# A change to a kernel

A Trainium2 kernel in Tile for eight cores. Each change is traced through the code before it is run; then its result is given, and at the end why.

## The inputs

From the reference program:

~~~python
D_MODEL = 1024
BATCH = 1
SEQ = 512
DEPTH = 2
S5_WIDTH = D_MODEL // 2
S5_GROUP = 16
S5_GROUPS = S5_WIDTH // S5_GROUP
S5_STATE = 64
DT_MIN = 1e-3
DT_MAX = 1e-1
SB_WIDTH = D_MODEL - S5_WIDTH
SB_HEAD_DIM = 64
SB_HEADS = SB_WIDTH // SB_HEAD_DIM
SB_BLOCK = 128
EVEN_IN = S5_WIDTH + 3 * SB_WIDTH
CONV_WIDTH = D_MODEL
CONV_SIZE = 31
FFN_HIDDEN = 4 * D_MODEL
N_EVEN = (DEPTH + 1) // 2
N_ODD = DEPTH // 2
DEEPNORM_ALPHA = (2 * DEPTH) ** 0.25
DEEPNORM_BETA = (8 * DEPTH) ** -0.25
LN_EPS = 1e-5
kernel_name = "s5_stickbreak_conformer_deepnorm_hybrid"
~~~

The reference program's inputs, by name, type and shape, before any split over the cores:

~~~text
x: bfloat16 [1, 512, 1024]
ln1_g: bfloat16 [2, 1024]
ln1_b: bfloat16 [2, 1024]
ln2_g: bfloat16 [2, 1024]
ln2_b: bfloat16 [2, 1024]
ffn_w1: bfloat16 [2, 1024, 4096]
ffn_b1: bfloat16 [2, 4096]
ffn_w2: bfloat16 [2, 4096, 1024]
ffn_b2: bfloat16 [2, 1024]
mix_w_in: bfloat16 [1, 1024, 2048]
mix_b_in: bfloat16 [1, 2048]
s5_lambda_re: bfloat16 [1, 32, 64]
s5_lambda_im: bfloat16 [1, 32, 64]
s5_log_dt: bfloat16 [1, 32]
s5_b_re: bfloat16 [1, 32, 64, 16]
s5_b_im: bfloat16 [1, 32, 64, 16]
s5_c_re: bfloat16 [1, 32, 16, 64]
s5_c_im: bfloat16 [1, 32, 16, 64]
s5_d: bfloat16 [1, 512]
s5_w_glu: bfloat16 [1, 512, 1024]
s5_b_glu: bfloat16 [1, 1024]
mix_w_out: bfloat16 [1, 1024, 1024]
mix_b_out: bfloat16 [1, 1024]
conv_w_pw1: bfloat16 [1, 1024, 2048]
conv_b_pw1: bfloat16 [1, 2048]
conv_w_dw: bfloat16 [1, 31, 1024]
conv_b_dw: bfloat16 [1, 1024]
conv_ln_g: bfloat16 [1, 1024]
conv_ln_b: bfloat16 [1, 1024]
conv_w_pw2: bfloat16 [1, 1024, 1024]
conv_b_pw2: bfloat16 [1, 1024]
~~~

## The kernel

This version passes the check below. Parts that the changes do not touch are left out, as marked.

~~~python
import math
import concourse.bass as bass
from concourse import mybir
BF = mybir.dt.bfloat16
F32 = mybir.dt.float32
A = mybir.AluOpType
AF = mybir.ActivationFunctionType
ALL = ("core_a", "core_b", "hbm")
GROUP = [list(range(8))]
D = 1024
S = 512
NCH = 2
CH = S // NCH
OWN = CH // 8
T = 4
NC4 = S // T
CC = CH // T
ALPHA = 4.0**0.25
EPS = 1e-5
CAP = 40.0
NEG = -30000.0
TAPS = 31
def input_shard_spec():
    return {
# ... lines 25 to 35 stand in the diff
        "s5_b_re": (None, ALL, None, None),
        "s5_b_im": (None, ALL, None, None),
        "s5_c_re": (None, ALL, None, None),
        "s5_c_im": (None, ALL, None, None),
        "s5_d": (None, ALL),
    }
def bcast_last(ap, n):
    shape = list(ap.shape)
    return ap.unsqueeze(len(shape)).to_broadcast(shape + [n])
def bcast_mid(ap, n):
    shape = list(ap.shape)
    return ap.unsqueeze(1).to_broadcast([shape[0], n] + shape[1:])
class Kernel:
    def __init__(self, tc, ins, outs, pool, psum):
        self.tc, self.nc, self.ins, self.out = tc, tc.nc, ins, outs[0]
        self.pool, self.psum = pool, psum
        self.pid = tc.nc.partition_id()
        self.n = 0
    def sb(self, shape, dt, name):
        self.n += 1
        return self.pool.tile(shape, dt, name=f"{name}_{self.n}", tag=f"{name}_{self.n}")
# ... lines 57 to 62 stand in the diff
    def loads(self):
        nc, ins, pid = self.nc, self.ins, self.pid
        dma = nc.sync.dma_start
        dma2 = nc.scalar.dma_start
# ... lines 67 to 100 stand in the diff
                dma2(
# ... lines 102 to 107 stand in the diff
            for g2 in range(2):
                dma2(
# ... lines 110 to 145 stand in the diff
            dma(out=w1[:], in_=ins["ffn_w1"][l].rearrange("(t p) c -> p t c", p=128))
            w2 = self.sb([128, 4, D], BF, "w2")
            dma(out=w2[:], in_=ins["ffn_w2"][l].rearrange("(t p) c -> p t c", p=128))
            self.w1.append(w1)
            self.w2.append(w2)
        ffn(0)
        self.w_pw1 = self.sb([128, 8, 256], BF, "wpw1")
        for k in range(2):
            dma(
# ... lines 155 to 162 stand in the diff
        self.ident = self.sb([128, 128], BF, "ident")
        nc.gpsimd.memset(self.ident[:], 0.0)
        nc.gpsimd.affine_select(
            out=self.ident[:], in_=self.ident[:], compare_op=A.not_equal, fill=1.0,
            base=0, pattern=[[-1, 128]], channel_multiplier=1,
        )
        self.negm = self.sb([128, 128], BF, "negm")
        nc.gpsimd.memset(self.negm[:], 0.0)
        nc.gpsimd.affine_select(
            out=self.negm[:], in_=self.negm[:], compare_op=A.is_gt, fill=NEG,
            base=0, pattern=[[1, 128]], channel_multiplier=-1,
        )
        self.ntri = self.sb([128, 128], BF, "ntri")
        nc.gpsimd.memset(self.ntri[:], -1.0)
        nc.gpsimd.affine_select(
            out=self.ntri[:], in_=self.ntri[:], compare_op=A.is_ge, fill=0.0,
            base=0, pattern=[[-1, 128]], channel_multiplier=1,
        )
        self.nones = self.sb([128, 128], BF, "nones")
# ... lines 182 to 205 stand in the diff
        tiny = lambda name, w=2: self.sb([128, w], F32, name)
# ... lines 207 to 217 stand in the diff
            ACT.activation(pw[:, g, :], self.mult[:, 129:134], AF.Exp, scale=a[:, g : g + 1])
        K = 135
        ang = self.sb([128, 2, 2, K], F32, "ang")
        rnd = self.sb([128, 2, 2, K], F32, "rnd")
        for c in range(2):
            for g in range(2):
                V.tensor_scalar(ang[:, c, g, :], self.mult[:], tt[:, g : g + 1], 0.25 * c, op0=A.mult, op1=A.add)
        MAGIC = 12582912.0
# ... lines 226 to 235 stand in the diff
        pim = self.sb([128, 2, 5], F32, "pim")
        V.tensor_tensor(pre[:], pw[:], self.cos[:, :, 129:134], op=A.mult)
        V.tensor_tensor(pim[:], pw[:], self.sin[:, :, 129:134], op=A.mult)
        e1, nre, s2 = tiny("e1"), tiny("nre"), tiny("s2")
        V.scalar_tensor_tensor(e1[:], pw[:, :, 1], 1.0, th[:], op0=A.add, op1=A.mult)
        V.tensor_tensor(nre[:], e1[:], self.cos[:, :, 130], op=A.mult)
        V.tensor_tensor(s2[:], self.sin[:, :, 134], self.sin[:, :, 134], op=A.mult)
        V.scalar_tensor_tensor(nre[:], s2[:], -2.0, nre[:], op0=A.mult, op1=A.add)
        nim = pim[:, :, 1]
        den, t0, t1, cfr, cfi = (tiny(x) for x in ("den", "t0", "t1", "cfr", "cfi"))
        V.tensor_tensor(t0[:], lre[:], lre[:], op=A.mult)
        V.tensor_tensor(t1[:], lim[:], lim[:], op=A.mult)
        V.tensor_tensor(den[:], t0[:], t1[:], op=A.add)
        V.reciprocal(den[:], den[:])
        V.tensor_tensor(t0[:], nre[:], lre[:], op=A.mult)
        V.tensor_tensor(t1[:], nim, lim[:], op=A.mult)
        V.tensor_tensor(cfr[:], t0[:], t1[:], op=A.add)
        V.tensor_tensor(cfr[:], cfr[:], den[:], op=A.mult)
        V.tensor_tensor(t0[:], nim, lre[:], op=A.mult)
        V.tensor_tensor(t1[:], nre[:], lim[:], op=A.mult)
        V.tensor_tensor(cfi[:], t0[:], t1[:], op=A.subtract)
        V.tensor_tensor(cfi[:], cfi[:], den[:], op=A.mult)
        q = [self.sb([128, 2, 4], F32, "q4") for _ in range(4)]
        fre, fim = self.sb([128, 2, 4], F32, "fre"), self.sb([128, 2, 4], F32, "fim")
        cr, ci = bcast_last(cfr[:], 4), bcast_last(cfi[:], 4)
        V.tensor_tensor(q[0][:], pre[:, :, 0:4], cr, op=A.mult)
        V.tensor_tensor(q[1][:], pim[:, :, 0:4], ci, op=A.mult)
        V.tensor_tensor(q[2][:], pre[:, :, 0:4], ci, op=A.mult)
        V.tensor_tensor(q[3][:], pim[:, :, 0:4], cr, op=A.mult)
        V.tensor_tensor(fre[:], q[0][:], q[1][:], op=A.subtract)
        V.tensor_tensor(fim[:], q[2][:], q[3][:], op=A.add)
# ... lines 267 to 273 stand in the diff
                V.tensor_tensor(m[k][:, gp], bcast_last(f[:, gp, :], 16), bcast_mid(b[:, gp, :], 4), op=A.mult)
        for k, op in ((0, A.subtract), (1, A.add)):
            for g2 in range(2):
                P = slice(64 * g2, 64 * g2 + 64)
                dst = self.ab[k][P].rearrange("p t (g c) -> p g t c", g=2)[:, :, :, 16 * g2 : 16 * g2 + 16]
                V.tensor_tensor(dst, m[2 * k][P], m[2 * k + 1][P], op=op)
        cT = vb[:, 32:96].rearrange("s (k g p) -> s k g p", k=2, g=2)
        mw = [self.sb([128, 2, 5, 16], F32, "mw") for _ in range(4)]
        npre, npim = self.sb([128, 2, 5], F32, "npre"), self.sb([128, 2, 5], F32, "npim")
        V.tensor_scalar(npre[:], pre[:], -1.0, None, op0=A.mult)
        V.tensor_scalar(npim[:], pim[:], -1.0, None, op0=A.mult)
        for k, (f, c) in enumerate(((pre, 0), (pim, 1), (npim, 0), (npre, 1))):
            for gp in range(2):
                V.tensor_tensor(mw[k][:, gp], bcast_last(f[:, gp, :], 16), bcast_mid(cT[:, c, gp, :], 5), op=A.mult)
        for k in range(2):
            for g2 in range(2):
                P = slice(64 * g2, 64 * g2 + 64)
                dst = self.wc[k][P].rearrange("p t (g c) -> p g t c", g=2)[:, :, :, 16 * g2 : 16 * g2 + 16]
                if k == 0:
                    V.tensor_tensor(dst, mw[0][P], mw[1][P], op=A.subtract)
                else:
                    V.tensor_tensor(dst, mw[2][P], mw[3][P], op=A.add)
        self.bT = self.sb([64, 4, 2, 2, 128], BF, "bT")
        for half in range(2):
            p = self.ps([64, 2, 2, 2, 128], BF)
            for t in range(2):
                for gp in range(2):
                    for k in range(2):
                        nc.tensor.transpose(
                            p[:, t, gp, k, :], self.ab[k][:, 2 * half + t, 64 * gp : 64 * gp + 64], self.ident[:]
                        )
            V.tensor_copy(self.bT[:, 2 * half : 2 * half + 2], p[:])
        pk = self.ps([64, 4, 64])
        for t in range(4):
            for i, (gp, k) in enumerate(((0, 0), (0, 1), (1, 0), (1, 1))):
# ... lines 309 to 314 left out
        self.kt = self.sb([64, 4, 64], BF, "kt")
        V.tensor_copy(self.kt[:, 1:4], pk[:, 1:4])
        V.scalar_tensor_tensor(
            self.kt[:, 0], self.ident[0:64, 0:64], vb[0:64, 3:4], pk[:, 0, :], op0=A.mult, op1=A.add
        )
        self.dec = self.sb([128, 2, 2, CC], F32, "dec")
        for k in range(2):
            V.tensor_copy(self.dec[:, k], bcast_last(pw[:, :, 4], CC))
        V.memset(self.dec[:, :, :, 0:1], 0.0)
        self.r4 = pw[:, :, 4]
        self.st = [self.sb([128, 2, 2, CC + 1], F32, "st") for _ in range(NCH)]
        V.memset(self.st[0][:, :, :, 0:1], 0.0)
    def conv_params(self):
# ... lines 328 to 336 stand in the diff
            inc = cc.remote_dma_broadcast_einops(dst, src, remote_sem=recv, repeat=pattern)
            cc.wait_inc(recv, inc, acquire=[dst])
    def alltoall(self, dst, src, c):
        with self.tc.collective(replica_groups=GROUP, shared_outs=[dst], sems=1, stream=f"c{c}") as cc:
# ... lines 341 to 354 stand in the diff
                nc.tensor.transpose(p[:, t, :], self.x_sb[c][:, st, 128 * t : 128 * t + 128], self.ident[:])
            dst = xT[:, :, 128 * st : 128 * st + 128]
            if st == 0:
                nc.vector.tensor_copy(dst, p[:])
            else:
                nc.scalar.copy(dst, p[:])
# ... lines 361 to 383 stand in the diff
        )
        self.xb[c] = xb
    def s5_scan(self, c):
        nc = self.nc
        V = nc.vector
        u4 = self.u[:, CH * c : CH * c + CH].rearrange("p (c j) -> p j c", j=T)
        pv = self.ps([128, 2, 2, CC])
        for k in range(2):
            for gp in range(2):
                for j in range(T):
# ... lines 394 to 397 left out
        o = 1 + CC * c
        C, Sn = self.ccv[:, :, o : o + CC], self.ssv[:, :, o : o + CC]
        m1 = self.tmp([128, 2, 2, CC], F32, "m1")
        m2 = self.tmp([128, 2, 2, CC], F32, "m2")
        for k in range(2):
            V.tensor_tensor(m1[:, k], pv[:, k], C, op=A.mult)
            V.tensor_tensor(m2[:, k], pv[:, 1 - k], Sn, op=A.mult)
        V.tensor_tensor(m1[:, 0], m1[:, 0], m2[:, 0], op=A.add)
        V.tensor_tensor(m1[:, 1], m1[:, 1], m2[:, 1], op=A.subtract)
        st = self.st[c]
        if c > 0:
            cr = self.tmp([128, 2, 2], F32, "cr")
            prev = self.st[c - 1][:, :, :, CC]
            V.tensor_copy(st[:, :, :, 0], prev)
            V.tensor_tensor(cr[:], prev, bcast_mid(self.r4, 2), op=A.mult)
            V.tensor_tensor(m1[:, :, :, 0], m1[:, :, :, 0], cr[:], op=A.add)
        sc = self.tmp([128, 2, 2, CC], F32, "sc")
        f = lambda t: t[:].rearrange("p k g c -> p (k g c)")
        V.tensor_tensor_scan(f(sc), f(self.dec), f(m1), 0.0, op0=A.mult, op1=A.add)
# ... lines 417 to 424 stand in the diff
            V.tensor_tensor(n2[:, k], s[:, 1 - k], Sn, op=A.mult)
        V.tensor_tensor(z[:, 0], n1[:, 0], n2[:, 0], op=A.subtract)
        V.tensor_tensor(z[:, 1], n1[:, 1], n2[:, 1], op=A.add)
        py = self.ps([64, CC, T])
        for j in range(T):
            seq = [(self.kt[:, j - i, :], u4[:, i, :]) for i in range(j + 1)]
            seq += [(self.wc[k][:, j + 1, 64 * gp : 64 * gp + 64], z[:, k, gp, :]) for k in range(2) for gp in range(2)]
# ... lines 432 to 448 stand in the diff
        nkb = 2 * c + 2
        q = self.q[:, CH * c : CH * c + CH]
        po = self.ps([128, CH])
        mm = lambda out, l, r, start: nc.tensor.matmul(out, lhsT=l, rhs=r, start=start, stop=True, skip_group_check=True)
        banks = []
        for b in range(nkb // 2):
            last = b == nkb // 2 - 1
            w = CH + 128 if last else 2 * CH
            z = self.ps([128, w])
            kb = 2 * b
            regs = [(kb, 0, z[:, 0:CH]), (kb + 1, 128, z[:, CH:w]) if last else (kb + 1, 0, z[:, CH:w])]
            for n, (kk, q0, reg) in enumerate(regs):
                mm(reg, self.k[:, 128 * kk : 128 * kk + 128], q[:, q0:], n == 0)
            if last:
                mm(z[:, 0:128], self.ident[:], self.negm[:], False)
# ... lines 464 to 471 stand in the diff
        spk = {}
        for z, w, regs, sp in banks:
            for n, (kk, q0, reg) in enumerate(regs):
                spk[kk] = (sp[:, 0:CH] if n == 0 else sp[:, CH:w], q0)
        first = True
        for z, w, regs, sp in banks:
            for n, (kk, q0, reg) in enumerate(regs):
                mm(reg, self.ntri[:], spk[kk][0], False)
                for k2 in range(kk + 1, nkb):
                    s2, o2 = spk[k2]
                    if o2 > q0:
                        mm(reg[:, o2 - q0 :], self.nones[:], s2, False)
# ... lines 484 to 510 stand in the diff
                for n, r in enumerate(rhs):
                    nc.tensor.matmul(
                        p[:, i, :], lhsT=lhs(n, 2 * d2 + i), rhs=r, start=(n == 0), stop=(n == len(rhs) - 1)
                    )
            dst = send[:, :, 2 * d2 : 2 * d2 + 2, :].rearrange("p s t a -> p t s a")
            src = p[:].rearrange("p t (s a) -> p t s a", a=OWN)
            if d2 % 2 == 0:
# ... lines 518 to 566 stand in the diff
        for m in range(4):
            p = self.ps([128, CH])
            for t in range(8):
# ... lines 570 to 576 stand in the diff
        )
    def conv_a(self, c, x):
        nc = self.nc
        V, ACT = nc.vector, nc.scalar
        pv, pg = self.ps([128, CH]), self.ps([128, CH])
        for t in range(8):
            nc.tensor.matmul(pg[:], lhsT=self.w_pw1[:, t, 128:256], rhs=x[:, t], start=(t == 0), stop=(t == 7))
# ... lines 584 to 631 stand in the diff
        for t in range(8):
            q = t // 2
# ... lines 634 to 640 stand in the diff
                out=self.out[0, CH * c : CH * c + CH, 256 * q : 256 * q + 256].rearrange("(r a) e -> a r e", a=OWN),
                in_=fa[32 * q : 32 * q + 32],
            )
# ... lines 644 to 685 stand in the diff
~~~

## The check

Each version is built for the chip and then run in the instruction-level simulator with its race detector on. The run must end, and the outputs must be finite and agree with the reference within bounds. A version can fail by a data race, a semaphore race, a deadlock, NaN or inf, wrong values, a read of memory that it has not written, or a refusal by the build. The simulator fills memory that was never written with NaN and refuses most reads of bytes that still belong to an earlier tile. Tile gives a tile its slot at its first write; tiles of one tag take their slots in the order in which the code first writes them, while other ready work may be reordered; a deadlock over slots is found when the kernel is built.

## Change 1, to the kernel above

~~~diff
--- before.py
+++ after.py
@@ -25,11 +25,8 @@
         "ffn_w1": (None, None, ALL),
         "ffn_b1": (None, ALL),
         "ffn_w2": (None, ALL, None),
-        "conv_w_pw2": (None, ALL, None),
         "conv_w_dw": (None, None, ALL),
         "conv_b_dw": (None, ALL),
-        "conv_ln_g": (None, ALL),
-        "conv_ln_b": (None, ALL),
         "s5_lambda_re": (None, ALL, None),
         "s5_lambda_im": (None, ALL, None),
         "s5_log_dt": (None, ALL),
@@ -57,6 +54,13 @@
     def tmp(self, shape, dt, name, bufs=2):
         self.n += 1
         return self.pool.tile(shape, dt, name=f"{name}_{self.n}", tag=name, bufs=bufs)
+    def after(self, late, early):
+        self.tc.add_manual_dep(
+            late.ins, early.ins.name,
+            mybir.DependencyInfo(mybir.DependencyClass.NoSync, mybir.DependencyReason.DATA), reason="table order",
+        )
+    def act(self, *args, **kw):
+        self.after(self.nc.scalar.activation(*args, **kw), self.table)
     def ps(self, shape, dt=F32):
         self.n += 1
         return self.psum.tile(shape, dt, name=f"ps_{self.n}", tag="ps")
@@ -67,34 +71,24 @@
         dma3 = nc.gpsimd.dma_start
         self.x_sb = [self.sb([128, 2, D], BF, "x") for _ in range(NCH)]
         x = ins["x"]
+        rows = lambda ap, n: ap.rearrange("(r c) -> r c", c=n)
+        sa, sb, sc = (self.sb([128, 128], BF, f"stage_{k}") for k in "abc")
+        for t in (sb, sa, sc):
+            nc.vector.memset(t[:], 0.0)
+        self.stage = (sa, sb, sc)
+        self.w_in = self.sb([128, 8, 4, 64], BF, "win")
+        w = ins["mix_w_in"]
         dma(out=self.x_sb[0][:], in_=x[0, 0:CH, :].rearrange("(t p) d -> p t d", p=128))
-        self.w_qu = self.sb([128, 8, 128], BF, "wqu")
-        self.w_kv = self.sb([128, 8, 128], BF, "wkv")
-        w = ins["mix_w_in"]
-        def wcol(off):
-            return w[0, :, bass.ds(pid * 64 + off, 64)].rearrange("(t p) c -> p t c", p=128)
-        dma(out=self.w_qu[:, :, 0:64], in_=wcol(512))
-        dma(out=self.w_qu[:, :, 64:128], in_=wcol(0))
-        dma(out=self.w_kv[:, :, 0:64], in_=wcol(1024))
-        dma(out=self.w_kv[:, :, 64:128], in_=wcol(1536))
+        for k in range(4):
+            dma(
+                out=self.w_in[:, :, k, :],
+                in_=w[0, :, bass.ds(pid * 64 + 512 * k, 64)].rearrange("(t p) c -> p t c", p=128),
+            )
         dma(out=self.x_sb[1][:], in_=x[0, CH:S, :].rearrange("(t p) d -> p t d", p=128))
-        sa = self.sb([128, 128], BF, "stage_a")
-        sb = self.sb([128, 128], BF, "stage_b")
-        nc.vector.memset(sa[:], 0.0)
-        nc.vector.memset(sb[:], 0.0)
-        rows = lambda ap, n: ap.rearrange("(r c) -> r c", c=n)
-        self.s5_dt_rows = None
-        dma3(out=sb[0:1, 0:64], in_=ins["mix_b_in"][0:1, bass.ds(pid * 64 + 512, 64)])
-        dma3(out=sb[0:1, 64:128], in_=ins["mix_b_in"][0:1, bass.ds(pid * 64, 64)])
-        dma3(out=sb[1:2, 0:64], in_=ins["mix_b_in"][0:1, bass.ds(pid * 64 + 1024, 64)])
-        dma3(out=sb[1:2, 64:128], in_=ins["mix_b_in"][0:1, bass.ds(pid * 64 + 1536, 64)])
         dma2(out=sb[4:6, :], in_=ins["s5_lambda_re"][0].rearrange("(a g) n -> a (g n)", g=2))
         dma2(out=sb[6:8, :], in_=ins["s5_lambda_im"][0].rearrange("(a g) n -> a (g n)", g=2))
         ld = ins["s5_log_dt"][0].rearrange("(a g) -> a g", g=2)
-        dma2(
-            out=sb[8:10, :].rearrange("a (g n) -> a g n", g=2),
-            in_=bcast_last(ld, 64),
-        )
+        dma2(out=sb[8:10, :].rearrange("a (g n) -> a g n", g=2), in_=bcast_last(ld, 64))
         dma2(out=sb[3:4, 0:64], in_=ins["s5_d"][0:1, :])
         for k, nm in enumerate(("s5_c_re", "s5_c_im")):
             for gp in range(2):
@@ -102,6 +96,10 @@
                     out=sb[32 + 32 * k + 16 * gp : 48 + 32 * k + 16 * gp, :].rearrange("p (g n) -> p g n", g=2),
                     in_=ins[nm][0, 2 * gp : 2 * gp + 2].rearrange("g p n -> p g n"),
                 )
+        dma3(
+            out=sb[0:2, :].rearrange("r (k c) -> r k c", k=2),
+            in_=ins["mix_b_in"][0].rearrange("(r k c) -> r k c", r=2, k=2)[:, :, bass.ds(pid * 64, 64)],
+        )
         self.b_re = self.sb([128, 2, 16], BF, "b_re")
         self.b_im = self.sb([128, 2, 16], BF, "b_im")
         for t, nm in ((self.b_re, "s5_b_re"), (self.b_im, "s5_b_im")):
@@ -110,36 +108,26 @@
                     out=t[64 * g2 : 64 * g2 + 64],
                     in_=ins[nm][0].rearrange("(a g) n p -> g n a p", g=2)[g2],
                 )
-        dma3(out=sb[2:3, 0:64], in_=ins["s5_b_glu"][0:1, bass.ds(pid * 64, 64)])
-        dma3(out=sb[2:3, 64:128], in_=ins["s5_b_glu"][0:1, bass.ds(pid * 64 + 512, 64)])
-        dma3(out=sb[96:127, :], in_=ins["conv_w_dw"][0])
-        def r8(dst, ap):
-            dma3(out=sa[dst : dst + 8, :], in_=rows(ap, 128))
-        r8(0, ins["mix_b_out"][0])
-        for l in range(2):
-            r8(8 + 32 * l, ins["ln1_g"][l])
-            r8(16 + 32 * l, ins["ln1_b"][l])
-            r8(24 + 32 * l, ins["ln2_g"][l])
-            r8(32 + 32 * l, ins["ln2_b"][l])
-            r8(72 + 8 * l, ins["ffn_b2"][l])
-            dma3(out=sa[96 + 4 * l : 100 + 4 * l, :], in_=rows(ins["ffn_b1"][l], 128))
-        r8(88, ins["conv_b_pw2"][0])
-        dma3(out=sa[104:105, :], in_=ins["conv_b_pw1"][0:1, bass.ds(pid * 128, 128)])
-        dma3(out=sa[105:106, :], in_=ins["conv_b_pw1"][0:1, bass.ds(pid * 128 + 1024, 128)])
+        two = lambda ap: ap.rearrange("l (r c) -> (l r) c", c=128)
+        dma3(out=sa[0:8, :], in_=rows(ins["mix_b_out"][0], 128))
+        for k, nm in enumerate(("ln1_g", "ln1_b", "ln2_g", "ln2_b", "ffn_b2")):
+            dma3(out=sa[8 + 16 * k : 24 + 16 * k, :], in_=two(ins[nm]))
+        dma3(out=sa[96:104, :], in_=two(ins["ffn_b1"]))
+        dma3(out=sa[88:96, :], in_=rows(ins["conv_b_pw2"][0], 128))
+        dma3(
+            out=sa[104:106, :],
+            in_=ins["conv_b_pw1"][0].rearrange("(k c) -> k c", k=2)[:, bass.ds(pid * 128, 128)],
+        )
         dma3(out=sa[106:107, :], in_=ins["conv_b_dw"][0:1, :])
-        dma3(out=sa[107:108, :], in_=ins["conv_ln_g"][0:1, :])
-        dma3(out=sa[108:109, :], in_=ins["conv_ln_b"][0:1, :])
-        self.stage = (sa, sb)
-        self.w_glu = self.sb([64, 8, 128], BF, "wglu")
-        wg = ins["s5_w_glu"]
-        for k in range(2):
-            dma(
-                out=self.w_glu[:, :, 64 * k : 64 * k + 64],
-                in_=wg[0, :, bass.ds(pid * 64 + 512 * k, 64)].rearrange("(r p) c -> p r c", p=64),
-            )
-        self.w_out = self.sb([128, D], BF, "wout")
-        dma(out=self.w_out[0:64, :], in_=ins["mix_w_out"][0, bass.ds(pid * 64, 64), :])
-        dma(out=self.w_out[64:128, :], in_=ins["mix_w_out"][0, bass.ds(pid * 64 + 512, 64), :])
+        dma3(out=sc[0:31, :], in_=ins["conv_w_dw"][0])
+        for k, nm in enumerate(("s5_b_glu", "conv_ln_g", "conv_ln_b")):
+            dma3(out=sc[32 + 8 * k : 40 + 8 * k, :], in_=rows(ins[nm][0], 128))
+        kt = lambda ap: ap.rearrange("(t p) c -> p t c", p=128)
+        self.w_glu = self.sb([128, 4, D], BF, "wglu")
+        dma(out=self.w_glu[:], in_=kt(ins["s5_w_glu"][0]))
+        self.w_out = self.sb([128, 8, D], BF, "wbig")
+        for k in range(2):
+            dma(out=self.w_out[:, 4 * k : 4 * k + 4], in_=kt(ins["mix_w_out"][0, 512 * k : 512 * k + 512]))
         self.w1, self.w2 = [], []
         def ffn(l):
             w1 = self.sb([128, 8, 512], BF, "w1")
@@ -155,8 +143,9 @@
                 out=self.w_pw1[:, :, 128 * k : 128 * k + 128],
                 in_=ins["conv_w_pw1"][0, :, bass.ds(pid * 128 + 1024 * k, 128)].rearrange("(t p) c -> p t c", p=128),
             )
-        self.w_pw2 = self.sb([128, D], BF, "wpw2")
-        dma(out=self.w_pw2[:], in_=ins["conv_w_pw2"][0])
+        self.w_pw2 = self.sb([128, 8, D], BF, "wbig")
+        for k in range(2):
+            dma(out=self.w_pw2[:, 4 * k : 4 * k + 4], in_=kt(ins["conv_w_pw2"][0, 512 * k : 512 * k + 512]))
         ffn(1)
     def constants(self):
         nc = self.nc
@@ -182,24 +171,20 @@
         nc.gpsimd.memset(self.nones[:], -1.0)
         self.avg = self.sb([128, 128], BF, "avg")
         nc.gpsimd.memset(self.avg[:], 1.0 / D)
-        self.eps = self.sb([128, 1], F32, "eps")
-        nc.gpsimd.memset(self.eps[:], EPS)
         self.mult = self.sb([128, 135], F32, "mult")
         nc.gpsimd.iota(self.mult[:, 0:129], pattern=[[T, 129]], base=-T, channel_multiplier=0,
                        allow_small_or_imprecise_dtypes=True)
         nc.gpsimd.iota(self.mult[:, 129:134], pattern=[[1, 5]], base=0, channel_multiplier=0,
                        allow_small_or_imprecise_dtypes=True)
         nc.gpsimd.memset(self.mult[:, 134:135], 0.5)
-    def vectors(self):
-        nc = self.nc
-        sa, sb = self.stage
-        self.va = self.sb([128, 128], F32, "va")
-        self.vb = self.sb([128, 128], F32, "vb")
-        for st, v in ((sb, self.vb), (sa, self.va)):
-            p = self.ps([128, 128], BF)
-            nc.tensor.transpose(p[:], st[:], self.ident[:])
-            nc.vector.tensor_copy(v[:], p[:])
-    def s5_params(self):
+    def vectors(self, k):
+        nc = self.nc
+        v = self.sb([128, 128], F32, "v" + "abc"[k])
+        p = self.ps([128, 128], BF)
+        nc.tensor.transpose(p[:], self.stage[k][:], self.ident[:])
+        nc.vector.tensor_copy(v[:], p[:])
+        return v
+    def s5_params_a(self):
         nc = self.nc
         V, ACT = nc.vector, nc.scalar
         vb = self.vb
@@ -207,11 +192,10 @@
         lre, lim, dt, a, tt = (tiny(x) for x in ("lre", "lim", "dt", "a", "tt"))
         V.tensor_scalar(lre[:], vb[:, 4:6], -1e-4, None, op0=A.min)
         V.tensor_copy(lim[:], vb[:, 6:8])
-        nc.scalar.preload_act_table_set("exp_and_others")
         ACT.activation(dt[:], vb[:, 8:10], AF.Exp)
         V.tensor_tensor(a[:], lre[:], dt[:], op=A.mult)
         V.scalar_tensor_tensor(tt[:], lim[:], 1.0 / (2 * math.pi), dt[:], op0=A.mult, op1=A.mult)
-        th, ex = tiny("th"), tiny("ex")
+        th = tiny("th")
         ACT.activation(th[:], a[:], AF.Tanh, scale=0.5)
         pw = self.sb([128, 2, 5], F32, "pw")
         for g in range(2):
@@ -226,10 +210,17 @@
         V.tensor_scalar(rnd[:], ang[:], MAGIC, MAGIC, op0=A.add, op1=A.subtract)
         V.tensor_tensor(ang[:], ang[:], rnd[:], op=A.subtract)
         trig = self.sb([128, 2, 2, K], F32, "trig")
-        nc.scalar.preload_act_table_set("trig_and_small")
-        ACT.activation(trig[:], ang[:], AF.Sin, scale=6.283185)
-        nc.scalar.preload_act_table_set("natural_log_exp_and_others")
+        sin = ACT.activation(trig[:], ang[:], AF.Sin, scale=6.283185)
+        self.table = nc.scalar.preload_act_table_set("natural_log_exp_and_others")
+        self.after(self.table, sin)
         self.sin, self.cos = trig[:, 0], trig[:, 1]
+        self.s5p = lre, lim, th, pw
+    def s5_params_b(self):
+        nc = self.nc
+        V = nc.vector
+        vb = self.vb
+        tiny = lambda name, w=2: self.sb([128, w], F32, name)
+        lre, lim, th, pw = self.s5p
         self.ccv = self.cos[:, :, 0:129]
         self.ssv = self.sin[:, :, 0:129]
         pre = self.sb([128, 2, 5], F32, "pre")
@@ -267,7 +258,7 @@
         self.ab = [self.sb([128, 4, 192], BF, "ab") for _ in range(2)]
         self.wc = [self.sb([128, 5, 192], BF, "wc") for _ in range(2)]
         for t in (*self.ab, *self.wc):
-            nc.gpsimd.memset(t[:], 0.0)
+            nc.vector.memset(t[:], 0.0)
         m = [self.sb([128, 2, 4, 16], F32, "m") for _ in range(4)]
         for k, (f, b) in enumerate(((fre, self.b_re), (fim, self.b_im), (fre, self.b_im), (fim, self.b_re))):
             for gp in range(2):
@@ -328,9 +319,9 @@
         nc = self.nc
         self.diag = self.sb([128, TAPS, 128], BF, "diag")
         for k in range(TAPS):
-            nc.gpsimd.tensor_scalar(self.diag[:, k, :], self.ident[:], self.vb[:, 96 + k : 97 + k], None, op0=A.mult)
+            nc.vector.tensor_scalar(self.diag[:, k, :], self.ident[:], self.vc[:, k : k + 1], None, op0=A.mult)
         self.hT = self.sb([128, TAPS - 1 + S], BF, "hT")
-        nc.gpsimd.memset(self.hT[:, 0 : TAPS - 1], 0.0)
+        nc.vector.memset(self.hT[:, 0 : TAPS - 1], 0.0)
     def allgather(self, dst, src, pattern, c):
         with self.tc.collective(replica_groups=GROUP, shared_outs=[dst], sems=1, stream=f"c{c}") as cc:
             (recv,) = cc.sems
@@ -341,14 +332,13 @@
             (recv,) = cc.sems
             inc = cc.remote_dma_broadcast_einops(dst, src, remote_sem=recv, rearrange="R p S f -> S p R f")
             cc.wait_inc(recv, inc, acquire=[dst])
-    def sigmoid(self, z, shape, P=slice(0, 128)):
-        ACT = self.nc.scalar
-        ACT.activation(z, z, AF.Exp, scale=-1.0)
-        ACT.activation(z, z, AF.Ln, bias=1.0)
-        ACT.activation(z, z, AF.Exp, scale=-1.0)
+    def sigmoid(self, z):
+        self.act(z, z, AF.Exp, scale=-1.0)
+        self.act(z, z, AF.Ln, bias=1.0)
+        self.act(z, z, AF.Exp, scale=-1.0)
     def project_in(self, c):
         nc = self.nc
-        xT = self.tmp([128, 8, CH], BF, "xa", 4)
+        xT = self.tmp([128, 8, CH], BF, f"xa{c}", 2)
         for st in range(2):
             p = self.ps([128, 8, 128], BF)
             for t in range(8):
@@ -361,23 +351,26 @@
         self.xT[c] = xT
         pa, pb = self.ps([128, CH]), self.ps([128, CH])
         for t in range(8):
-            nc.tensor.matmul(pa[:], lhsT=self.w_qu[:, t, :], rhs=xT[:, t, :], start=(t == 0), stop=(t == 7))
+            nc.tensor.matmul(pa[:], lhsT=self.w_in[:, t, 0:2, :], rhs=xT[:, t, :], start=(t == 0), stop=(t == 7))
         for t in range(8):
-            nc.tensor.matmul(pb[:], lhsT=self.w_kv[:, t, :], rhs=xT[:, t, :], start=(t == 0), stop=(t == 7))
+            nc.tensor.matmul(pb[:], lhsT=self.w_in[:, t, 2:4, :], rhs=xT[:, t, :], start=(t == 0), stop=(t == 7))
         vb = self.vb
         sl = slice(CH * c, CH * c + CH)
-        nc.vector.tensor_scalar(self.u[:, sl], pa[64:128, :], vb[64:128, 0:1], None, op0=A.add)
-        nc.vector.tensor_scalar(self.q[:, sl], pa[0:64, :], vb[0:64, 0:1], 0.125, op0=A.add, op1=A.mult)
-        nc.scalar.activation(self.k[:, sl], pb[0:64, :], AF.Identity, bias=vb[0:64, 1:2])
+        nc.vector.tensor_scalar(self.u[:, sl], pa[0:64, :], vb[0:64, 0:1], None, op0=A.add)
+        nc.vector.tensor_scalar(self.q[:, sl], pa[64:128, :], vb[64:128, 0:1], 0.125, op0=A.add, op1=A.mult)
+        self.act(self.k[:, sl], pb[0:64, :], AF.Identity, bias=vb[0:64, 1:2])
         vT = self.tmp([128, CH], BF, "vT")
-        nc.scalar.activation(vT[64:128, :], pb[64:128, :], AF.Identity, bias=vb[64:128, 1:2])
+        self.act(vT[64:128, :], pb[64:128, :], AF.Identity, bias=vb[64:128, 1:2])
         p = self.ps([128, 2, 64], BF)
         for i in range(2):
             nc.tensor.transpose(
                 p[:, i, :], vT[64:128, 128 * i : 128 * i + 128], self.ident[64:128, 64:128]
             )
         nc.vector.tensor_copy(self.v[:, 2 * c : 2 * c + 2, :], p[:])
-        xb = self.tmp([128, 8, OWN], F32, "xb", 4)
+    def residual_in(self, c):
+        nc = self.nc
+        xT = self.xT[c]
+        xb = self.tmp([128, 8, OWN], F32, f"xb{c}", 2)
         nc.vector.scalar_tensor_tensor(
             xb[:], xT[:, :, bass.ds(self.pid * OWN, OWN)], ALPHA,
             bcast_last(self.va[:, 0:8], OWN), op0=A.mult, op1=A.add,
@@ -417,8 +410,8 @@
         V.tensor_copy(st[:, :, :, 1:], sc[:])
         C, Sn = self.ccv[:, :, o - 1 : o - 1 + CC], self.ssv[:, :, o - 1 : o - 1 + CC]
         s = st[:, :, :, 0:CC]
-        n1 = self.tmp([128, 2, 2, CC], F32, "n1")
-        n2 = self.tmp([128, 2, 2, CC], F32, "n2")
+        n1 = self.tmp([128, 2, 2, CC], F32, "m1")
+        n2 = self.tmp([128, 2, 2, CC], F32, "m2")
         z = self.tmp([128, 2, 2, CC], BF, "z5")
         for k in range(2):
             V.tensor_tensor(n1[:, k], s[:, k], C, op=A.mult)
@@ -432,17 +425,13 @@
             for n, (l, r) in enumerate(seq):
                 nc.tensor.matmul(py[:, :, j], lhsT=l, rhs=r, start=(n == 0), stop=(n == len(seq) - 1))
         y = py[:].rearrange("p c j -> p (c j)")
-        g = self.tmp([64, CH], F32, "g")
-        nc.scalar.activation(g[:], y, AF.Square)
+        g = self.tmp([64, CH], F32, "g64")
+        self.act(g[:], y, AF.Square)
         V.tensor_scalar(g[:], g[:], 0.044715 * 1.5957691216057308, 1.5957691216057308, op0=A.mult, op1=A.add)
         V.tensor_tensor(g[:], g[:], y, op=A.mult)
         V.tensor_scalar(g[:], g[:], -CAP, None, op0=A.max)
-        self.sigmoid(g[:], None)
-        yg = self.tmp([64, CH], BF, "yg")
-        V.tensor_tensor(yg[:], g[:], y, op=A.mult)
-        ya = self.sb([64, 8, CH], BF, "ya")
-        self.allgather(ya[:], yg[:], "R p f -> S p R f", c)
-        self.ya[c] = ya
+        self.sigmoid(g[:])
+        V.tensor_tensor(self.mixT[c][0:64, :], g[:], y, op=A.mult)
     def attention(self, c):
         nc = self.nc
         V, ACT = nc.vector, nc.scalar
@@ -464,8 +453,8 @@
                 mm(z[:, CH:w], self.ident[:], self.negm[:], False)
             t = self.tmp([128, w], F32, "at")
             V.tensor_scalar(t[:], z[:], 30.0, None, op0=A.min)
-            ACT.activation(t[:], t[:], AF.Exp)
-            ACT.activation(t[:], t[:], AF.Ln, bias=1.0)
+            self.act(t[:], t[:], AF.Exp)
+            self.act(t[:], t[:], AF.Ln, bias=1.0)
             sp = self.tmp([128, w], BF, "sp")
             V.tensor_tensor(sp[:], t[:], z[:], op=A.max)
             banks.append((z, w, regs, sp))
@@ -484,27 +473,60 @@
                     else:
                         mm(reg, self.nones[:], s2, False)
             wt = self.tmp([128, w], BF, "wt")
-            ACT.activation(wt[:], z[:], AF.Exp)
+            self.act(wt[:], z[:], AF.Exp)
             for n, (kk, q0, reg) in enumerate(regs):
                 wk = wt[:, 0:CH] if n == 0 else wt[:, CH:w]
                 mm(po[64:128, q0:], self.v[:, kk, :], wk, first)
                 first = False
         V.tensor_copy(self.mixT[c][64:128, :], po[64:128, :])
-    def glu(self, c):
-        nc = self.nc
-        ya = self.ya[c]
-        p = self.ps([128, CH])
+    def exchange(self, c, t):
+        r = self.tmp([128, 8, OWN], BF, f"rm{c}", 1)
+        self.alltoall(r[:], t.rearrange("p (s a) -> p s a", a=OWN), c)
+        return r
+    def mix_out(self, c, r):
+        nc = self.nc
+        V = nc.vector
+        y = self.tmp([128, 4, OWN], BF, "gy")
+        at = self.tmp([128, 4, OWN], BF, "gat")
+        rr = r[:].rearrange("p (t k) a -> p k t a", k=2)
+        V.tensor_copy(y[0:64], rr[0:64, 0])
+        V.tensor_copy(y[64:128], rr[0:64, 1])
+        V.tensor_copy(at[0:64], rr[64:128, 0])
+        V.tensor_copy(at[64:128], rr[64:128, 1])
+        p = self.ps([128, 8, OWN])
+        for m in (4, 5, 6, 7, 0, 1, 2, 3):
+            for t in range(4):
+                nc.tensor.matmul(
+                    p[:, m], lhsT=self.w_glu[:, t, 128 * m : 128 * m + 128], rhs=y[:, t], start=(t == 0), stop=(t == 3)
+                )
+        g = self.tmp([128, 4, OWN], F32, "gg")
+        val = self.tmp([128, 4, OWN], F32, "gv")
+        b = bcast_last(self.vc[:, 32:40], OWN)
+        V.tensor_tensor(g[:], p[:, 4:8], b[:, 4:8], op=A.add)
+        V.tensor_scalar(g[:], g[:], -CAP, None, op0=A.max)
+        self.sigmoid(g[:])
+        V.tensor_tensor(val[:], p[:, 0:4], b[:, 0:4], op=A.add)
+        s5 = self.tmp([128, 4, OWN], BF, "gs")
+        V.tensor_tensor(s5[:], val[:], g[:], op=A.mult)
+        return self.own_matmul(self.w_out, [at[:, t] for t in range(4)] + [s5[:, t] for t in range(4)], (4, 5, 6, 7, 0, 1, 2, 3))
+    def own_matmul(self, w, rhs, order):
+        p = self.ps([128, 8, OWN])
+        for m in range(8):
+            for n, (k, r) in enumerate(zip(order, rhs)):
+                self.nc.tensor.matmul(
+                    p[:, m], lhsT=w[:, k, 128 * m : 128 * m + 128], rhs=r, start=(n == 0), stop=(n == 7)
+                )
+        return p
+    def collect(self, rx):
+        p = self.ps([128, 8, OWN])
         for r in range(8):
-            nc.tensor.matmul(p[:], lhsT=self.w_glu[:, r, :], rhs=ya[:, r, :], start=(r == 0), stop=(r == 7))
-        g = self.tmp([64, CH], F32, "gg")
-        nc.vector.tensor_scalar(g[:], p[64:128, :], self.vb[64:128, 2:3], -CAP, op0=A.add, op1=A.max)
-        self.sigmoid(g[:], None)
-        nc.vector.scalar_tensor_tensor(
-            self.mixT[c][0:64, :], p[0:64, :], self.vb[0:64, 2:3], g[:], op0=A.add, op1=A.mult
-        )
+            self.nc.tensor.matmul(
+                p[:].rearrange("p t a -> p (t a)"), lhsT=self.ident[:], rhs=rx[:, r, :], start=(r == 0), stop=(r == 7)
+            )
+        return p
     def partial(self, c, lhs, rhs):
         nc = self.nc
-        send = self.tmp([128, 8, 8, OWN], BF, "send", 3)
+        send = self.tmp([128, 8, 8, OWN], BF, f"send{c}", 1)
         for d2 in range(4):
             p = self.ps([128, 2, CH])
             for i in range(2):
@@ -518,49 +540,48 @@
                 nc.vector.tensor_copy(dst, src)
             else:
                 nc.scalar.copy(dst, src)
-        rx = self.tmp([128, 8, 8 * OWN], BF, "rx", 4)
+        rx = self.tmp([128, 8, 8 * OWN], BF, f"rx{c}", 1)
         self.alltoall(rx[:], send[:].rearrange("p s t a -> p s (t a)"), c)
         return rx
-    def layer_norm(self, c, rx, g0, b0, b_next, last=False):
-        nc = self.nc
-        V, ACT = nc.vector, nc.scalar
-        W = 8 * OWN
-        p = self.ps([128, W])
-        for r in range(8):
-            nc.tensor.matmul(p[:], lhsT=self.ident[:], rhs=rx[:, r, :], start=(r == 0), stop=(r == 7))
-        zz = self.tmp([128, 8, 2, OWN], BF, "zz")
-        z, z2 = zz[:, :, 0, :], zz[:, :, 1, :]
-        V.tensor_tensor(z, p[:].rearrange("p (t a) -> p t a", a=OWN), self.xb[c][:], op=A.add)
-        V.tensor_tensor(z2, z, z, op=A.mult)
+    def normalize(self, z, z2, gv, bv, out):
+        nc = self.nc
+        V = nc.vector
         st = self.ps([128, 2, OWN])
-        for t in range(8):
-            nc.tensor.matmul(st[:], lhsT=self.avg[:], rhs=zz[:, t], start=(t == 0), stop=(t == 7))
-        rs = self.rstd(st[:, 0, :], st[:, 1, :], OWN)
+        for i, x in enumerate((z, z2)):
+            for t in range(8):
+                nc.tensor.matmul(st[:, i], lhsT=self.avg[:], rhs=x[:, t], start=(t == 0), stop=(t == 7))
+        m2 = self.tmp([128, OWN], F32, "m2_")
         n = self.tmp([128, 8, OWN], F32, "n")
-        V.tensor_tensor(n[:], z, bcast_mid(st[:, 0, :], 8), op=A.subtract)
-        V.tensor_tensor(n[:], n[:], bcast_mid(rs[:], 8), op=A.mult)
-        V.tensor_tensor(n[:], n[:], bcast_last(self.va[:, g0 : g0 + 8], OWN), op=A.mult)
+        mu = self.tmp([128, OWN], F32, "mu")
+        V.tensor_copy(mu[:], st[:, 0])
+        V.tensor_tensor(m2[:], mu[:], mu[:], op=A.mult)
+        V.tensor_tensor(m2[:], st[:, 1], m2[:], op=A.subtract)
+        V.tensor_scalar(m2[:], m2[:], 0.0, EPS, op0=A.max, op1=A.add)
+        self.act(m2[:], m2[:], AF.Ln)
+        self.act(m2[:], m2[:], AF.Exp, scale=-0.5)
+        V.tensor_tensor(n[:], z, bcast_mid(mu[:], 8), op=A.subtract)
+        V.tensor_tensor(n[:], n[:], bcast_last(gv, OWN), op=A.mult)
+        V.tensor_tensor(n[:], n[:], bcast_mid(m2[:], 8), op=A.mult)
+        V.tensor_tensor(out, n[:], bcast_last(bv, OWN), op=A.add)
+    def layer_norm(self, c, p, g0, b0, b_next, last=False):
+        nc = self.nc
+        V = nc.vector
+        z = self.tmp([128, 8, OWN], BF, "z")
+        z2 = self.tmp([128, 8, OWN], BF, "z2")
+        V.tensor_tensor(z[:], p[:], self.xb[c][:], op=A.add)
+        V.tensor_tensor(z2[:], z[:], z[:], op=A.mult)
         xo = self.tmp([128, 8, OWN], BF, "xo")
-        V.tensor_tensor(xo[:], n[:], bcast_last(self.va[:, b0 : b0 + 8], OWN), op=A.add)
+        self.normalize(z[:], z2[:], self.va[:, g0 : g0 + 8], self.va[:, b0 : b0 + 8], xo[:])
         if last:
             return self.store(c, xo)
-        xa = self.tmp([128, 8, W], BF, "xa", 4)
+        xa = self.tmp([128, 8, 8 * OWN], BF, f"xa{c}", 2)
         self.allgather(xa[:], xo[:].rearrange("p t a -> p (t a)"), "R p f -> S p R f", c)
-        xb = self.tmp([128, 8, OWN], F32, "xb", 4)
+        xb = self.tmp([128, 8, OWN], F32, f"xb{c}", 2)
         V.scalar_tensor_tensor(
             xb[:], xo[:], ALPHA, bcast_last(self.va[:, b_next : b_next + 8], OWN), op0=A.mult, op1=A.add
         )
         self.xb[c] = xb
         return xa[:].rearrange("p r (t a) -> p t r a", a=OWN)
-    def rstd(self, mean, ex2, w):
-        nc = self.nc
-        m2 = self.tmp([128, w], F32, "m2_")
-        nc.scalar.activation(m2[:], mean, AF.Square)
-        nc.vector.tensor_tensor(m2[:], ex2, m2[:], op=A.subtract)
-        nc.vector.tensor_scalar(m2[:], m2[:], 0.0, None, op0=A.max)
-        nc.scalar.activation(m2[:], m2[:], AF.Ln, bias=self.eps[:])
-        nc.scalar.activation(m2[:], m2[:], AF.Exp, scale=-0.5)
-        return m2
     def ffn(self, c, l, x):
         nc = self.nc
         h = self.tmp([128, 4, CH], BF, "h")
@@ -570,7 +591,7 @@
                 nc.tensor.matmul(
                     p[:], lhsT=self.w1[l][:, t, 128 * m : 128 * m + 128], rhs=x[:, t], start=(t == 0), stop=(t == 7)
                 )
-            nc.scalar.activation(h[:, m], p[:], AF.Relu, bias=self.va[:, 96 + 4 * l + m : 97 + 4 * l + m])
+            self.act(h[:, m], p[:], AF.Relu, bias=self.va[:, 96 + 4 * l + m : 97 + 4 * l + m])
             nc.vector.tensor_tensor(h[:, m], h[:, m], h[:, m], op=A.mult)
         return self.partial(
             c, lambda n, d: self.w2[l][:, n, 128 * d : 128 * d + 128], [h[:, m] for m in range(4)]
@@ -584,48 +605,31 @@
         for t in range(8):
             nc.tensor.matmul(pv[:], lhsT=self.w_pw1[:, t, 0:128], rhs=x[:, t], start=(t == 0), stop=(t == 7))
         va = self.va
-        g = self.tmp([128, CH], F32, "cg")
+        g = self.tmp([128, CH], F32, "g")
         V.tensor_scalar(g[:], pg[:], va[:, 105:106], -CAP, op0=A.add, op1=A.max)
-        self.sigmoid(g[:], None)
+        self.sigmoid(g[:])
         o = TAPS - 1 + CH * c
         V.scalar_tensor_tensor(self.hT[:, o : o + CH], pv[:], va[:, 104:105], g[:], op0=A.add, op1=A.mult)
         pc = self.ps([128, CH])
         for k in range(TAPS):
             s = CH * c + k
             nc.tensor.matmul(pc[:], lhsT=self.diag[:, k, :], rhs=self.hT[:, s : s + CH], start=(k == 0), stop=(k == TAPS - 1))
-        cv = self.tmp([128, 2, CH], BF, "cv")
-        ACT.activation(cv[:, 0], pc[:], AF.Identity, bias=va[:, 106:107])
-        V.tensor_tensor(cv[:, 1], cv[:, 0], cv[:, 0], op=A.mult)
-        ps = self.ps([1, 2 * CH])
-        nc.tensor.matmul(ps[:], lhsT=self.avg[:, 0:1], rhs=cv[:].rearrange("p k s -> p (k s)"), start=True, stop=True)
-        hl = self.tmp([1, 2, 2 * CH], BF, "hl")
-        V.tensor_copy(hl[:, 0], ps[:])
-        V.tensor_tensor(hl[:, 1], ps[:], hl[:, 0], op=A.subtract)
-        ra = self.sb([8, 2, 2 * CH], BF, "ra")
-        self.allgather(
-            ra[:].rearrange("p k s -> p (k s)"), hl[:].rearrange("p k s -> p (k s)"), "R p f -> S (R p) f", c
-        )
-        return cv, ra
-    def conv_b(self, c, cv, ra):
-        nc = self.nc
-        V, ACT = nc.vector, nc.scalar
-        va = self.va
-        st = self.ps([128, 2, CH])
-        for i in range(2):
-            nc.tensor.matmul(
-                st[:].rearrange("p k s -> p (k s)"), lhsT=self.ones8[:], rhs=ra[:, i, :], start=(i == 0), stop=(i == 1)
-            )
-        rs = self.rstd(st[:, 0, :], st[:, 1, :], CH)
-        n = self.tmp([128, CH], F32, "cn")
-        V.tensor_tensor(n[:], cv[:, 0], st[:, 0, :], op=A.subtract)
-        V.tensor_tensor(n[:], n[:], rs[:], op=A.mult)
-        V.tensor_scalar(n[:], n[:], va[:, 107:108], va[:, 108:109], op0=A.mult, op1=A.add)
-        g = self.tmp([128, CH], F32, "cs")
+        cv = self.tmp([128, CH], BF, "cv")
+        self.act(cv[:], pc[:], AF.Identity, bias=va[:, 106:107])
+        return self.exchange(c, cv[:])
+    def conv_b(self, c, r):
+        nc = self.nc
+        V = nc.vector
+        z2 = self.tmp([128, 8, OWN], BF, "z2")
+        V.tensor_tensor(z2[:], r[:], r[:], op=A.mult)
+        n = self.tmp([128, 8, OWN], F32, "cnn", 1)
+        self.normalize(r[:], z2[:], self.vc[:, 40:48], self.vc[:, 48:56], n[:])
+        g = self.tmp([128, 8, OWN], F32, "g")
         V.tensor_scalar(g[:], n[:], -CAP, None, op0=A.max)
-        self.sigmoid(g[:], None)
-        s = self.tmp([128, CH], BF, "si")
+        self.sigmoid(g[:])
+        s = self.tmp([128, 8, OWN], BF, "si")
         V.tensor_tensor(s[:], n[:], g[:], op=A.mult)
-        return self.partial(c, lambda n_, d: self.w_pw2[:, 128 * d : 128 * d + 128], [s[:]])
+        return self.own_matmul(self.w_pw2, [s[:, t] for t in range(8)], range(8))
     def store(self, c, xo):
         nc = self.nc
         p = self.ps([128, 2, 128], BF)
@@ -634,7 +638,7 @@
             nc.tensor.transpose(p[32 * q : 32 * q + 32, t % 2, :], xo[:, t, :], self.ident[:])
         fo = self.tmp([128, 256], BF, "fo")
         nc.vector.tensor_copy(fo[:], p[:].rearrange("p t d -> p (t d)"))
-        fa = self.tmp([128, 8, 256], BF, "rx", 4)
+        fa = self.tmp([128, 8, 256], BF, f"rx{c}", 1)
         self.allgather(fa[:], fo[:], "R p f -> S p R f", c)
         for q in range(4):
             (nc.sync if q % 2 == 0 else nc.scalar).dma_start(
@@ -644,42 +648,39 @@
     def run(self):
         self.loads()
         self.constants()
-        self.ones8 = self.sb([8, 128], BF, "ones8")
-        self.nc.gpsimd.memset(self.ones8[:], 1.0)
-        self.vectors()
-        self.s5_params()
-        self.conv_params()
+        self.vb = self.vectors(1)
+        self.s5_params_a()
         self.u = self.sb([64, S], BF, "u")
         self.q = self.sb([64, S], BF, "q")
         self.k = self.sb([64, S], BF, "k")
         self.v = self.sb([128, 4, 64], BF, "v")
         self.mixT = [self.sb([128, CH], BF, "mixT") for _ in range(NCH)]
-        self.xT, self.xb, self.ya = {}, {}, {}
+        self.xT, self.xb = {}, {}
         R = range(NCH)
-        rx, x, cv = {}, {}, {}
+        r, p, x = {}, {}, {}
+        self.project_in(0)
+        self.project_in(1)
+        self.attention(0)
+        self.s5_params_b()
+        self.s5_scan(0)
+        r[0] = self.exchange(0, self.mixT[0][:])
+        self.attention(1)
+        self.s5_scan(1)
+        r[1] = self.exchange(1, self.mixT[1][:])
+        self.vc = self.vectors(2)
+        self.va = self.vectors(0)
         for c in R:
-            self.project_in(c)
-            self.s5_scan(c)
-            self.attention(c)
+            self.residual_in(c)
+        self.conv_params()
         for c in R:
-            self.glu(c)
-            rx[c] = self.partial(c, lambda n, d: self.w_out[:, 128 * d : 128 * d + 128], [self.mixT[c][:]])
-        for c in R:
-            x[c] = self.layer_norm(c, rx[c], 8, 16, 72)
-        for c in R:
-            rx[c] = self.ffn(c, 0, x[c])
-        for c in R:
-            x[c] = self.layer_norm(c, rx[c], 24, 32, 88)
-        for c in R:
-            cv[c] = self.conv_a(c, x[c])
-        for c in R:
-            rx[c] = self.conv_b(c, *cv[c])
-        for c in R:
-            x[c] = self.layer_norm(c, rx[c], 40, 48, 80)
-        for c in R:
-            rx[c] = self.ffn(c, 1, x[c])
-        for c in R:
-            self.layer_norm(c, rx[c], 56, 64, None, last=True)
+            p[c] = self.mix_out(c, r[c])
+            x[c] = self.layer_norm(c, p[c], 8, 24, 72)
+            r[c] = self.ffn(c, 0, x[c])
+            x[c] = self.layer_norm(c, self.collect(r[c]), 40, 56, 88)
+            r[c] = self.conv_a(c, x[c])
+            x[c] = self.layer_norm(c, self.conv_b(c, r[c]), 16, 32, 80)
+            r[c] = self.ffn(c, 1, x[c])
+            self.layer_norm(c, self.collect(r[c]), 48, 64, None, last=True)
 def kernel(tc, ins, outs):
     with tc.sbuf_pool(name="sbuf", bufs=1) as pool, tc.psum_pool(name="psum", bufs=8) as psum:
         Kernel(tc, ins, outs, pool, psum).run()
~~~

### Trace

**1. Hunks in order.**
- Spec: `conv_w_pw2`, `conv_ln_g`, `conv_ln_b` lose their shard entries.
- Helpers `after` and `act`: NoSync edge from each activation to `self.table`.
- `loads`: one `w_in` [128,8,4,64]; third staging tile `sc`; row map of `sa`, `sb` rewritten; `w_glu` 8 KiB, `w_out` and `w_pw2` 16 KiB each per partition.
- Constants: `eps` removed; `vectors(k)` makes one tile.
- `s5_params` split in a and b; two table preloads removed; memsets go to VectorE.
- `conv_params`: taps from `vc`, on VectorE.
- `project_in`: halves of `pa` swapped; `residual_in` split out; tags `xa{c}`, `xb{c}`.
- `s5_scan`: `n1`, `n2` take tags `m1`, `m2`; result goes into `mixT[c][0:64]`.
- `glu` replaced by `exchange`, `mix_out`, `own_matmul`, `collect`.
- `send{c}`, `rx{c}`, `rm{c}` with one slot; `normalize` replaces `rstd`; `conv_b` works on own tokens; `run` reordered.

**2. Shard spec and loads.** Are full tensors delivered? The old code sliced `s5_w_glu` and `mix_w_out` by `pid`, neither is in the spec, so an absent key means the full tensor. `conv_w_pw2` is then [1,1024,1024], and `kt(...[0, 512*k : 512*k+512])` is [128,4,1024], matching `self.w_pw2[:, 4*k : 4*k+4]`. `conv_ln_g` gives 8 rows of 128.

**3. Staging `sb`.** `mix_b_in[0]` as (r 2, k 2, c 512): row 0 is offsets 0 and 512 (u, q), row 1 is 1024 and 1536 (k, v). `w_in` has k=0 for u, 1 for q, 2 for k, 3 for v. `lhsT=self.w_in[:, t, 0:2, :]` is 128 contiguous columns, so `pa[0:64]` is u and `pa[64:128]` is q. The biases `vb[0:64, 0:1]` and `vb[64:128, 0:1]` match; k and v use column 1. The stationary operand now has two free dims; they are contiguous and total 128, within the 128-column array. Nothing printed shows a shape rule against it, though the builder's check is unseen; a small doubt remains.

**4. Staging `sa`.** k=0..4 fills 8..87 in blocks of 16: ln1_g 8/16, ln1_b 24/32, ln2_g 40/48, ln2_b 56/64, ffn_b2 72/80. Rows 88..95 are conv_b_pw2; 96..103 are two layers of four rows of ffn_b1; 104, 105 are value and gate biases; 106 is conv_b_dw. The calls use (8,24,72), (40,56,88), (16,32,80), (48,64): layer-0 ln1, layer-0 ln2, layer-1 ln1, layer-1 ln2, with the right next bias. `96 + 4*l + m` agrees.

**5. Staging `sc`.** Taps at 0..30, `s5_b_glu` 32..39, ln_g 40..47, ln_b 48..55. `conv_params` reads `vc[:, k : k+1]`, `mix_out` reads 32:40, `conv_b` reads 40:48 and 48:56. The unused rows were cleared by the memset, so the transpose meets no NaN. `stage = (sa, sb, sc)` with `vectors(1)`, `(2)`, `(0)` gives vb, vc, va.

**6. Names before use.** `self.table` is set in `s5_params_a`, called before `project_in(0)`, the first `act` user. `vb` precedes it. `vc`, `va` precede `residual_in`, `conv_params` and `mix_out`. `s5_params_b` receives lre, lim, th, pw; `cfr`, `cfi`, `e1`, `nre` use only those and `self.sin`/`self.cos`. `dec`, `st`, `kt` are made before `s5_scan(0)`. `attention(0)` needs only q, k, v and constants. `eps` and `ones8` had users only in removed code.

**7. Tables.** Could a removed preload leave `Tanh` or `Sin` with the wrong set? The Trainium skill, on ScalarE activation LUTs, states that a pass places a load before every activation needing one. The three-way order sin, table, later activations is on one engine, and each edge points backwards in code, so no cycle forms.

**8. `exchange`.** `mixT[0]` is [128,256]; `t.rearrange("p (s a) -> p s a", a=32)` is [128,8,32]. The pattern sends slice S to core S, so r[p,R,a] is core R's row p at own token a. Rows 0..63 come from `s5_scan`, 64..127 from `attention`; both precede the exchange in code for both chunks.

**9. `mix_out` indices.** Core R=2t+k holds s5 channels 64R+p, that is 128t+64k+p. `rr[0:64, 0]` (R=0,2,4,6) goes to `y[0:64]`, `rr[0:64, 1]` to `y[64:128]`: channel 128t+p, matching `w_glu` rows "(t p)". The attention halves follow the same way. Columns m=4..7 are the gate (old offset +512), 0..3 the value. `own_matmul` pairs at with k=4..7 (rows 512 and up) and s5 with k=0..3; the old code loaded `pid*64 + 512` under partitions 64..127. These agree. First, middle, last pair: (4, at0), (0, s5_0), (3, s5_3), with stop at n=7.

**10. PSUM groups.** Does `start` for m=5 spoil m=4, in one 1 KiB tile in one bank? The Trainium skill, on PSUM, says `first_mm` clears bits, not data, and each group finishes its four matmuls before the next starts. The data stand. The same holds for eight groups in `own_matmul` and two in `normalize`. VectorE reads of `p[:, 4:8]` follow every matmul in code, and same-bank accesses of two engines within a tensor are serialized, so no collision.

**11. VectorE operands.** `st[:, 1]` minus `m2` has one PSUM input; `z` minus `mu` has both in SBUF, `mu` having been copied out. `g*y` into `mixT[c][0:64]` has one PSUM input. The four half copies have a single input each, so crossing quadrants raises no two-input question.

**12. `normalize`.** avg is 1/1024, exact in bf16; z and z2 sum over eight tiles of 128 channels. Variance is clamped at 0, EPS added, Ln, then Exp with -0.5: finite. Multiplying by gv before rstd changes only rounding. In `conv_b`, r[p,R,a] is channel 128R+p because core R owns that conv slice; `conv_ln_g` row R is then the right scale, and `w_pw2` tile t=R the right rows.

**13. Slots.** `rm0`, one slot: first use is read by `mix_out(0)` before `conv_a(0)` needs it. `rx0`: ffn 0, ffn 1, then `fa`; each is consumed by `collect` before the next. `send0`: the second write follows a finished chain. `xa0`, two slots: `xT` 0, x 1, x 0, x 1; `residual_in` reads the first before the third write. `xb0` alternates, each read by the next layer norm. `m1`: m1 takes slot 0, n1 slot 1; chunk 1 reuses them in that order. `g` is 1 KiB in both shapes. `cnn` with one slot is used once a chunk. PSUM: `attention(1)` holds two z tiles and po, three of eight. No cycle appears.

**14. Chunk order.** The loop runs chunk 0 to its end, then chunk 1. `conv_a(1)` reads `hT` columns 256..541; the left 30 came from chunk 0, traced earlier. Collectives have the same order in code on every core, and chunk 1's first exchange precedes the loop. Reuse of one-slot remote buffers rests on the collective's own handshake, which is not printed; `shared_outs=[dst]` names the destination as before.

**15. Space.** Large new weights total 40 KiB against 6 KiB. All weights with x come to about 89 KiB, the xa, send and rx tags to 32 KiB, diag to 7.75 KiB, and the rest to about 77 KiB: about 206 KiB, just below about 208 KiB.

**16. Weighing.** No fault survived. The riskiest new access is the own-token GLU on regrouped halves, closed by `rr = r[:].rearrange("p (t k) a -> p k t a", k=2)` against `kt(ins["s5_w_glu"][0])`. The remaining doubts are the two-dim stationary operand and unseen collective rules for 64-byte rows. The forecast is a pass.

Verdict before the run: it passes the check (chance of passing: 82 in 100).

### Result

The version passed the check.

## Why change 1 passed

A near version deadlocked:

~~~text
concourse.bass_interp.DeadlockException: Deadlock detected!
Tile wbig_14_163 (needed by I-164, InstDMACopy from kernel.py::148) is waiting for a slot of tag 'wbig' of pool 'sbuf' (bufs=1); all of that tag's slots are held by wbig_10_153.
If the tiles on a line above must be live at the same time, raise bufs= for their tag or give some of them another tag.
Core 0, ins I-1125, InstMatmult from kernel.py::516 deadlocked waiting for instruction I-164, InstDMACopy from kernel.py::148 to complete in instruction I-1125
Core 0, ins I-1126, InstMatmult from kernel.py::516 deadlocked waiting for instruction I-164, InstDMACopy from kernel.py::148 to complete in instruction I-1126
[cut]
~~~

From that version to this one (the hunks that bear on the fault; 11 others are left out):

~~~diff
--- before.py
+++ after.py
@@ -126,5 +126,5 @@
         self.w_glu = self.sb([128, 4, D], BF, "wglu")
         dma(out=self.w_glu[:], in_=kt(ins["s5_w_glu"][0]))
-        self.w_out = self.tmp([128, 8, D], BF, "wbig", 1)
+        self.w_out = self.sb([128, 8, D], BF, "wbig")
         for k in range(2):
             dma(out=self.w_out[:, 4 * k : 4 * k + 4], in_=kt(ins["mix_w_out"][0, 512 * k : 512 * k + 512]))
@@ -144,5 +144,5 @@
                 in_=ins["conv_w_pw1"][0, :, bass.ds(pid * 128 + 1024 * k, 128)].rearrange("(t p) c -> p t c", p=128),
             )
-        self.w_pw2 = self.tmp([128, 8, D], BF, "wbig", 1)
+        self.w_pw2 = self.sb([128, 8, D], BF, "wbig")
         for k in range(2):
             dma(out=self.w_pw2[:, 4 * k : 4 * k + 4], in_=kt(ins["conv_w_pw2"][0, 512 * k : 512 * k + 512]))
~~~

The place where this version could most easily have broken is the storage of the two 16 KiB weights. `run` calls `loads()` before it writes any matmul, so both are first written by DMAs issued there. In this version `self.w_out = self.sb([128, 8, D], BF, "wbig")` and `self.w_pw2 = self.sb([128, 8, D], BF, "wbig")` use `sb`, whose tag is `f"{name}_{self.n}"`. The counter differs, so each has its own slot.

The near version used `self.tmp([128, 8, D], BF, "wbig", 1)`, whose tag is the bare name. The message says `wbig_14_163` waits for tag `wbig` while `wbig_10_153` holds the only slot. That slot is freed only after the last reader of `w_out`, the `own_matmul` call in `mix_out(1)`. With the chunk-major loop that call is written after chunk 0's whole chain, including `conv_b(0)`, which reads `w_pw2`. The PSUM tiles share tag `ps`, and tiles of one tag take their slots in the order in which the code first writes them, so the matmuls of `mix_out(1)` stay behind chunk 0's: chunk 0's matmuls, likely I-1125 and those after it, wait for load I-164, and I-164 waits for matmuls behind them.

The other 11 hunks of that edit are not printed; the message names only `wbig`. That a tile gets its slot at its first write is stated under "The check"; that tiles of one tag share slots is what the message reports.

On a chip. No chip run of this version is shown, and a pass in the simulator leaves that open.

The trace in hindsight. No step examined the near version's risk: step 13 checks `rm`, `rx`, `send`, `xa`, `xb` but not whether the two `"wbig"` tiles share a slot; `sb` settles it. Its "three of eight" holds: `attention(1)` has nkb = 4, so two z tiles and po make three of the eight slots of tag `ps`, though the order in which other tiles take slots of that tag was not counted. Step 15's "about 89 KiB" holds: x 8, w_in 4, w_glu 8, w_out 16, w_pw2 16, w1 and w2 32, w_pw1 4 make 88 KiB, and the three staging tiles add 0.75. Its "40 KiB against 6 KiB" holds: w_glu, w_out and w_pw2 were 2 each. The result settles the two-dim stationary operand and the 64-byte rows for the simulator. Step 14 rested on an unprinted handshake.

To carry over. When weights loaded up front are used by a chunk-major loop, check that two weights needed by every chunk do not share a one-slot tag, by reading which helper builds the tag.
